# A change to a kernel

A Trainium2 kernel in Tile. Each change is traced through the code before it is run; then its result is given, and at the end why.

## The inputs

From the reference program:

~~~python
D_MODEL = 2048
BATCH = 1
SEQ = 256
DEPTH = 1
DEC_BATCH = 8
DEC_SEQ = 1
PAST_LEN = 2048
PAGE_SIZE = 128
D_MIX = D_MODEL
D_A = D_MIX // 2
D_B = D_MIX - D_A
H_A = 4
DK = D_A // H_A
DV = D_A // H_A
G_B = 8
CONV_W = 3
D_FF = 5504
CHUNK = 64
GATE_CAP = 15.0
EPS = 1e-6
D_IN_TOT = 4 * D_A + 2 * H_A + 3 * D_B
kernel_name = "hymba_mlstm_shortconv_macaron_step"
_drawn_inputs = setup_inputs
def setup_inputs(seed: int = 0) -> dict:
    key = jax.random.key(seed)
    ks = iter(jax.random.split(key, 32))
    f32 = jnp.float32
    def nrm(shape, scale):
        return jax.random.normal(next(ks), shape, f32) * scale
    def gain(shape):
        return 1.0 + nrm(shape, 0.05)
    b_in = jax.random.normal(next(ks), (DEPTH, H_A), f32) * 0.1
    b_fg = 3.0 + jax.random.normal(next(ks), (DEPTH, H_A), f32) * 0.1
    return {
        "x_prompt": nrm((BATCH, SEQ, D_MODEL), 1.0),
        "x_sample": nrm((DEC_BATCH, DEC_SEQ, D_MODEL), 1.0),
        "state_mlstm_C": nrm((DEPTH, DEC_BATCH, H_A, DK, DV), 0.1),
        "state_mlstm_n": nrm((DEPTH, DEC_BATCH, H_A, DK), 0.1),
        "state_mlstm_m": nrm((DEPTH, DEC_BATCH, H_A), 1.0),
        "state_conv": nrm((DEPTH, DEC_BATCH, CONV_W - 1, D_B), 1.0),
        "norm_ffn1": gain((DEPTH, D_MODEL)),
        "ffn1_gate": nrm((DEPTH, D_MODEL, D_FF), D_MODEL ** -0.5),
        "ffn1_up": nrm((DEPTH, D_MODEL, D_FF), D_MODEL ** -0.5),
        "ffn1_down": nrm((DEPTH, D_FF, D_MODEL), D_FF ** -0.5),
        "norm_mix": gain((DEPTH, D_MODEL)),
        "w_in": nrm((DEPTH, D_MODEL, D_IN_TOT), D_MODEL ** -0.5),
        "b_gates": jnp.concatenate([b_in, b_fg], axis=-1),
        "conv_w": nrm((DEPTH, CONV_W, D_B), CONV_W ** -0.5),
        "conv_b": nrm((DEPTH, D_B), 0.02),
        "norm_mlstm": gain((DEPTH, D_A)),
        "norm_conv": gain((DEPTH, D_B)),
        "w_out": nrm((DEPTH, D_MIX, D_MODEL), D_MIX ** -0.5),
        "norm_ffn2": gain((DEPTH, D_MODEL)),
        "ffn2_gate": nrm((DEPTH, D_MODEL, D_FF), D_MODEL ** -0.5),
        "ffn2_up": nrm((DEPTH, D_MODEL, D_FF), D_MODEL ** -0.5),
        "ffn2_down": nrm((DEPTH, D_FF, D_MODEL), D_FF ** -0.5),
        "norm_final": gain((D_MODEL,)),
    }
def setup_inputs(seed=0):
    import zlib
    import numpy as np
    out = dict(_drawn_inputs(seed))
    spreads = {}
    factors = {'conv_b': 4.82, 'norm_mlstm': 3.775, 'norm_ffn2': 3.65}
    for name, (base, spread) in spreads.items():
        noise = np.random.default_rng([zlib.crc32(name.encode()), seed]).standard_normal(out[name].shape)
        drawn = base * np.exp(spread * noise) if base else spread * noise
        out[name] = __import__('jax').numpy.asarray(drawn.astype(out[name].dtype))
    for name, factor in factors.items():
        out[name] = (out[name] * factor).astype(out[name].dtype)
    return out
~~~

## The kernel

This version passes the check below.

~~~python
from contextlib import ExitStack
import concourse.bass as bass
import concourse.tile as tile
from concourse import mybir
from concourse.masks import make_identity
from concourse._compat import with_exitstack
F32 = mybir.dt.float32
F32R = mybir.dt.float32r
AF = mybir.ActivationFunctionType
ALU = mybir.AluOpType
D = 2048
KB = D // 128
SEQ = 256
NS = 8
T = SEQ + NS
DFF = 5504
NFB = DFF // 128
HALVES = (range(0, 22), range(22, NFB))
DA = 1024
NH = 4
HD = 256
EPS = 1e-6
CAP = 15.0
RS = {n: (2.0 * n) ** (-1.0 / 3.0) for n in (D, HD, 128)}
WK = 8
AHEAD = 3
FIRST = [(0, 1), (1, 1)] + [(k, 2) for k in range(2, KB, 2)]
V_N1, V_MIX, V_N2, V_FIN = 0, 16, 32, 48
V_ML, V_NC, V_CB, V_CW = 64, 72, 80, 88
NV = 112
Q, K, V, O, GB, GC, XC = (8 * i for i in range(7))
def head_blocks(hd):
    return [p + 2 * hd + i for p in (Q, K, V) for i in range(2)]
def conv_blocks(cb):
    return [GC + cb, XC + cb, GB + cb]
MIX_ORDER = "h0 c0 h1 c1 h2 c2 h3 c3 c4 c5 c6 c7 o0 o1 o2 o3 o4 o5 o6 o7".split()
def mix_blocks(item):
    n = int(item[1])
    return {"h": head_blocks, "c": conv_blocks, "o": lambda ob: [O + ob]}[item[0]](n)
def weight_plan(a):
    plan = []
    def add(key, src, n, m=128):
        parts = -(-n // WK)
        cut = [n * i // parts for i in range(parts + 1)]
        for k0, k1 in zip(cut, cut[1:]):
            plan.append((key, src[:, k0:k1, :], k1 - k0, m, False))
    def ffn(layer, first):
        gu, d = a[f"w{layer}gu"], a[f"w{layer}d"]
        for half, blocks in enumerate(HALVES):
            for j in blocks:
                if j >= first:
                    add((layer, "g", j), gu[j, 0], KB)
                    add((layer, "u", j), gu[j, 1], KB)
            for db in range(KB):
                b0, b1 = blocks[0], blocks[-1] + 1
                add((layer, "d", half, db), d[db][:, b0:b1, :], b1 - b0)
    four = a["w1gu"][0:2].rearrange("j g p k m -> p (j g) k m")
    for k0, n in FIRST:
        plan.append(("four", four[:, :, k0 : k0 + n, :], 4 * n, 128, True))
    ffn("1", 2)
    add("gates", a["wg"], KB, 64)
    for item in MIX_ORDER:
        for b in mix_blocks(item):
            add(("in", b), a["win"][b], KB)
    for db in range(KB):
        add(("out", db), a["wout"][db], KB)
    ffn("2", 0)
    return plan
@with_exitstack
def hymba_step(ctx: ExitStack, tc: tile.TileContext, a: dict):
    nc = tc.nc
    PSUM = bass.MemoryType.PSUM
    const = ctx.enter_context(tc.tile_pool(name="const", bufs=1))
    hpool = ctx.enter_context(tc.tile_pool(name="hpool", bufs=1))
    xpool = ctx.enter_context(tc.tile_pool(name="xpool", bufs=1))
    wpool = ctx.enter_context(tc.tile_pool(name="wpool", bufs=3))
    tmp = ctx.enter_context(tc.tile_pool(name="tmp", bufs=2))
    psum = ctx.enter_context(tc.tile_pool(name="psum", bufs=4, space=PSUM))
    vecs = const.tile([128, NV], F32, name="vecs")
    h = []
    hpair = []
    for kb in range(0, KB, 2):
        t = hpool.tile([128, 2, T], F32, name=f"h{kb}", tag=f"h{kb}")
        hpair.append(t)
        h += [t[:, 0, :], t[:, 1, :]]
    bg = const.tile([64, 1], F32, name="bg")
    nc.gpsimd.dma_start(bg, a["bg"])
    ctx.enter_context(tc.manual_schedule())
    nc.sync.dma_start(vecs, a["vecs"])
    warm = const.tile([128, 1], F32, name="warm")
    nc.vector.memset(warm, 0.0)
    nc.scalar.copy(warm, warm)
    ones = const.tile([128, 128], F32, name="ones")
    nc.vector.memset(ones, 1.0)
    zeros = const.tile([128, SEQ], F32, name="zeros")
    nc.vector.memset(zeros, 0.0)
    eps = {}
    for n, s in RS.items():
        eps[n] = const.tile([128, 1], F32, name=f"eps{n}")
        nc.vector.memset(eps[n], EPS / (s * s))
    ident = const.tile([128, 128], F32, name="ident")
    make_identity(nc, ident)
    plan = weight_plan(a)
    ready = []
    def fetch():
        if not plan:
            return
        key, src, n, m, four = plan.pop(0)
        raw = wpool.tile([128, WK, 128], F32, tag="wraw", name="wraw", bufs=4)[:, :n, :m]
        dst = raw.rearrange("p (f k) m -> p f k m", f=4) if four else raw
        nc.sync.dma_start(dst, src)
        hi = wpool.tile([128, WK, 128], F32R, tag="whi", name="whi", bufs=AHEAD + 1)
        nc.scalar.copy(hi[:, :n, :m], raw)
        lo = wpool.tile([128, WK, 128], F32R, tag="wlo", name="wlo", bufs=AHEAD + 1)
        nc.vector.tensor_tensor(
            lo[:, :n, :m], raw, hi[:, :n, :m].bitcast(F32), op=ALU.subtract
        )
        ready.append((key, hi, lo, n))
    seq, agenda = [0], {}
    def at(delta, fn, *args):
        agenda.setdefault(int(seq[0]) + delta, []).append((fn, args))
    def tick(step=None):
        if step is None:
            seq[0] = int(seq[0]) + 1
        else:
            seq[0] += step
        for fn, args in agenda.pop(seq[0], []):
            fn(*args)
    def bank():
        return psum.tile([128, 512], F32, tag="ps", name="ps", bufs=8)
    def three(ps, wh, wl, xk, first, last):
        nc.tensor.matmul(ps, wh, xk[:, 0, :], start=first, stop=False)
        nc.tensor.matmul(ps, wh, xk[:, 1, :], start=False, stop=False)
        nc.tensor.matmul(ps, wl, xk[:, 0, :], start=False, stop=last)
    def product(key, x, order, m=128):
        tick()
        ps = bank()[:m, :T]
        k, half = 0, 0.5
        while k < len(order):
            while plan and len(ready) < AHEAD:
                fetch()
            got, hi, lo, n = ready.pop(0)
            assert got == key, (got, key)
            for i in range(n):
                three(
                    ps, hi[:, i, :m], lo[:, i, :m], x[order[k]], k == 0, k == len(order) - 1
                )
                k += 1
            fetch()
            tick(half)
            half = 0
        return ps
    def products4(x, ahead):
        ps = [bank()[:, :T] for _ in range(4)]
        ahead(FIRST[0])
        fetch()
        for g, (k0, n) in enumerate(FIRST):
            if g + 1 < len(FIRST):
                ahead(FIRST[g + 1])
                fetch()
            else:
                while len(ready) < AHEAD + 1:
                    fetch()
            _, hi, lo, _ = ready.pop(0)
            for k in range(n):
                for j in range(4):
                    three(
                        ps[j], hi[:, n * j + k, :], lo[:, n * j + k, :], x[k0 + k],
                        k0 + k == 0, k0 + k == KB - 1,
                    )
        return ps
    def t264(tag, bufs=2, p=128):
        return tmp.tile([p, T], F32, tag=tag, name=tag, bufs=bufs)
    def split(dst, src, gain=None):
        if gain is None:
            nc.scalar.copy(dst[:, 0, :], src)
            nc.vector.tensor_tensor(
                dst[:, 1, :], src, dst[:, 0, :].bitcast(F32), op=ALU.subtract
            )
        else:
            nc.scalar.activation(dst[:, 0, :], src, AF.Copy, scale=gain)
            nc.vector.scalar_tensor_tensor(
                dst[:, 1, :], src, gain, dst[:, 0, :].bitcast(F32),
                op0=ALU.mult, op1=ALU.subtract,
            )
    def rsqrt(out, ssum, n):
        s = RS[n]
        y = t264("rs_y", 1)
        w = ssum.shape[-1]
        nc.scalar.activation(
            y[:, :w], ssum, AF.Abs_reciprocal_sqrt, bias=eps[n], scale=1.0 / (n * s * s)
        )
        q = t264("rs_q", 1)
        nc.vector.scalar_tensor_tensor(
            q[:, :w], y[:, :w], -1.0, y[:, :w], op0=ALU.mult, op1=ALU.mult
        )
        nc.vector.scalar_tensor_tensor(
            q[:, :w], ssum, n * EPS, q[:, :w], op0=ALU.add, op1=ALU.mult
        )
        nc.vector.scalar_tensor_tensor(
            out, q[:, :w], 3.0 * n * s * s, y[:, :w], op0=ALU.add, op1=ALU.mult
        )
    def column_sums(*src):
        ps = bank()[:, : src[0].shape[-1]]
        for i, s in enumerate(src):
            nc.tensor.matmul(ps, ones, s, start=(i == 0), stop=(i == len(src) - 1))
        return ps
    class Norm:
        def __init__(self, tag, col):
            self.tag, self.col, self.x, self.acc = tag, col, [None] * KB, None
        def block(self, kb, by_dve=False):
            self.cut(kb)
            self.square(kb, by_dve)
        def cut(self, kb):
            x = xpool.tile([128, 2, T], F32R, tag=f"x{kb}", name=f"x{self.tag}{kb}")
            split(x, h[kb], vecs[:, self.col + kb : self.col + kb + 1])
            self.x[kb] = x
            return x
        def square(self, kb, by_dve=False):
            eng = nc.vector if by_dve else nc.gpsimd
            if self.acc is None:
                self.acc = t264("acc", 1)
                eng.tensor_tensor(self.acc, h[kb], h[kb], op=ALU.mult)
            else:
                sq = t264("sq")
                eng.tensor_tensor(sq, h[kb], h[kb], op=ALU.mult)
                nc.gpsimd.tensor_tensor(self.acc, self.acc, sq, op=ALU.add)
        def finish(self, *rest):
            self.r = t264("rstd", 1)
            rsqrt(self.r, column_sums(self.acc, *rest), D)
    def ffn(layer, norm, done, start=None):
        with tc.tile_pool(name=f"act_{norm.tag}", bufs=1) as apool:
            first = True
            for half, blocks in enumerate(HALVES):
                act = {}
                for i, j in enumerate(blocks):
                    if start is not None and j < 2:
                        if j == 0:
                            ps4 = start()
                        pg, pu = ps4[2 * j : 2 * j + 2]
                    else:
                        pg = product((layer, "g", j), norm.x, range(KB))
                        pu = None
                    if first:
                        norm.finish()
                        first = False
                    zg = t264("ta")
                    nc.vector.tensor_tensor(zg, pg, norm.r, op=ALU.mult)
                    sg = t264("tb")
                    nc.scalar.activation(sg, zg, AF.Silu)
                    if pu is None:
                        pu = product((layer, "u", j), norm.x, range(KB))
                    zu = t264("tc")
                    nc.vector.tensor_tensor(zu, pu, norm.r, op=ALU.mult)
                    nc.vector.tensor_tensor(zu, zu, sg, op=ALU.mult)
                    t = apool.tile([128, 2, T], F32R, tag=f"a{i}", name=f"a{i}")
                    split(t, zu)
                    act[j] = t
                for db in range(KB):
                    ps = product((layer, "d", half, db), act, list(blocks))
                    nc.vector.scalar_tensor_tensor(
                        h[db], ps, 0.5, h[db], op0=ALU.mult, op1=ALU.add
                    )
                    if half == 1:
                        done(db)
    n1 = Norm("1", V_N1)
    def ahead(part):
        k0, n = part
        nc.sync.dma_start(
            hpair[k0 // 2][:, k0 % 2 : k0 % 2 + n, :], a["xt"][:, k0 : k0 + n, :]
        )
        for kb in range(k0, k0 + n):
            n1.block(kb, kb % 2 == 0)
    nm = Norm("m", V_MIX)
    ffn("1", n1, nm.block, lambda: products4(n1.x, ahead))
    n2 = Norm("2", V_N2)
    mix(tc, a, nm, n2, h, dict(
        const=const, tmp=tmp, psum=psum, ident=ident, ones=ones, zeros=zeros, vecs=vecs, bg=bg,
        product=product, split=split, rsqrt=rsqrt, column_sums=column_sums, t264=t264,
        bank=bank, at=at, tick=tick,
    ))
    nf = Norm("f", V_FIN)
    def done(kb):
        gain = vecs[:, V_FIN + kb : V_FIN + kb + 1]
        if kb < KB - 1:
            nf.square(kb)
            nc.scalar.activation(h[kb], h[kb], AF.Copy, scale=gain)
        else:
            sq = t264("sq")
            nc.vector.tensor_tensor(sq, h[kb], h[kb], op=ALU.mult)
            nf.finish(sq)
            nc.scalar.activation(h[kb], h[kb], AF.Copy, scale=gain)
    ffn("2", n2, done)
    for kb in range(KB):
        nc.vector.tensor_tensor(h[kb], h[kb], nf.r, op=ALU.mult)
        if kb < 2:
            nc.sync.dma_start(a["yt"][:, kb, :], h[kb])
        elif kb % 2:
            nc.sync.dma_start(a["yt"][:, kb - 1 : kb + 1, :], hpair[kb // 2])
def mix(tc, a, nm, n2, h, e):
    nc = tc.nc
    const, tmp, psum, vecs, zeros, ones = (
        e["const"], e["tmp"], e["psum"], e["vecs"], e["zeros"], e["ones"])
    ident, bg = e["ident"], e["bg"]
    product, split, rsqrt, column_sums, t264 = (
        e["product"], e["split"], e["rsqrt"], e["column_sums"], e["t264"])
    bank, at, tick = e["bank"], e["at"], e["tick"]
    all_k = range(KB)
    def project(b, out=None, tag="ta"):
        ps = product(("in", b), nm.x, all_k)
        z = out if out is not None else t264(tag)
        nc.vector.tensor_tensor(z, ps, nm.r, op=ALU.mult)
        return z
    outer = ExitStack()
    keep = outer.enter_context(tc.tile_pool(name="keep", bufs=1))
    x3 = [None] * 16
    for cb in range(8):
        x3[8 + cb] = keep.tile([128, 2, T], F32R, tag=f"yb{cb}", name=f"yb{cb}")
    ha = [keep.tile([128, 2, T], F32, tag=f"ha{i}", name=f"ha{i}") for i in range(NH)]
    inner = ExitStack()
    mp = inner.enter_context(tc.tile_pool(name="mixp", bufs=1))
    psg = product("gates", nm.x, all_k, m=64)
    nm.finish()
    zg = t264("ta", p=64)
    nc.vector.tensor_tensor(zg, psg, nm.r[:64], op=ALU.mult)
    bg15 = const.tile([64, 1], F32, name="bg15")
    nc.vector.tensor_scalar_mul(bg15, bg, 1.0 / CAP)
    gl = mp.tile([64, T], F32, name="gl")
    la, lb, lc = (t264(tag, p=64) for tag in ("tb", "tc", "yc"))
    f = slice(32, 64)
    rows = mp.tile([8, 2 * HD + 2], F32, tag="r", name="rows")
    rows = rows[:4, : 2 * SEQ].rearrange("p (j t) -> p j t", j=2)
    drows = tc.dram_tile([4, 2, SEQ], F32, name="drows")
    icol = mp.tile([128, 2, 4], F32, name="icol")
    sm = mp.tile([8, 6, 4], F32, name="sm")
    mi, ms, si, wi, em, rd = (sm[:, i, :] for i in range(6))
    m0 = mp.tile([8, 4], F32, name="m0")
    nc.gpsimd.dma_start(m0, a["m0"])
    buf = mp.tile([128, 8, NS, 2], F32, name="buf")
    nc.gpsimd.dma_start(buf, a["conv0"])
    cvp = mp.tile([128, 8, 2], F32, name="cvp")
    cvs = mp.tile([128, 8, NS, 2], F32, name="cvs")
    def gates_cap():
        nc.scalar.activation(zg, zg, AF.Tanh, bias=bg15, scale=1.0 / CAP)
        nc.vector.tensor_scalar_mul(gl, zg, CAP)
        nc.scalar.activation(la[f], gl[f], AF.Abs)
        nc.scalar.activation(la[f], la[f], AF.Exp, scale=-1.0)
    def gates_log():
        nc.vector.tensor_scalar_add(lb[f], la[f], 2.0)
        nc.vector.reciprocal(lb[f], lb[f])
        nc.vector.tensor_tensor(la[f], la[f], lb[f], op=ALU.mult)
        nc.vector.tensor_tensor(lb[f], la[f], la[f], op=ALU.mult)
        nc.vector.tensor_scalar_mul(lc[f], lb[f], 1.0 / 15.0)
    def gates_series():
        for n in (13, 11, 9, 7, 5, 3):
            nc.vector.scalar_tensor_tensor(
                lc[f], lc[f], 1.0 / n, lb[f], op0=ALU.add, op1=ALU.mult
            )
    def gates_rows():
        nc.vector.scalar_tensor_tensor(lc[f], lc[f], 1.0, la[f], op0=ALU.add, op1=ALU.mult)
        nc.vector.tensor_scalar_min(lb[f], gl[f], 0.0)
        nc.vector.scalar_tensor_tensor(gl[f], lc[f], -2.0, lb[f], op0=ALU.mult, op1=ALU.add)
        nc.vector.tensor_copy(rows[:, 0, :], gl[32:36, :SEQ])
        nc.vector.tensor_tensor_scan(
            rows[:, 1, :], rows[:, 0, :], gl[0:4, :SEQ], 0.0, op0=ALU.add, op1=ALU.max
        )
        nc.gpsimd.dma_start(drows, rows)
        nc.gpsimd.dma_start(a["m_p"], rows[:, 1, SEQ - 1 : SEQ])
    def gates_by_token():
        pst = bank()
        for sb in range(2):
            nc.tensor.transpose(
                pst[:, 64 * sb : 64 * sb + 64], gl[:, 128 * sb : 128 * sb + 128], ident[:64, :64]
            )
        nc.tensor.transpose(pst[:8, 128:192], gl[:, SEQ:T], ident[:64, :64])
        nc.vector.tensor_copy(
            icol, pst[:, 0:128].rearrange("p (s c) -> p s c", s=2)[:, :, 0:4]
        )
        gs = mp.tile([8, 64], F32, name="gs")
        nc.vector.tensor_copy(gs, pst[:8, 128:192])
        nc.vector.tensor_tensor(mi, gs[:, 32:36], m0, op=ALU.add)
        nc.vector.tensor_tensor(ms, mi, gs[:, 0:4], op=ALU.max)
        nc.vector.tensor_tensor(si, mi, ms, op=ALU.subtract)
        nc.vector.tensor_tensor(wi, gs[:, 0:4], ms, op=ALU.subtract)
        nc.scalar.activation(sm[:, 2:4, :], sm[:, 2:4, :], AF.Exp)
        nc.scalar.activation(em, ms, AF.Exp, scale=-1.0)
        nc.gpsimd.dma_start(a["m_s"], ms)
    for n, fn in enumerate((gates_cap, gates_log, gates_series, gates_rows, gates_by_token)):
        at(n + 1, fn)
    class Head:
        def __init__(self, hd):
            self.hd = hd
            self.n = mp.tile([8, HD], F32, tag="n", name="n")
            nc.gpsimd.dma_start(self.n, a["n0"][:, hd])
            at(4, self.load_decays)
            at(5, self.mask_log_f)
            at(6, self.decays)
            at(7, self.mask_decays)
            qkv = []
            for n, b in enumerate(head_blocks(hd)):
                t = mp.tile([128, T], F32, tag=f"qkv{n}", name="qkv", bufs=2)
                qkv.append(project(b, out=t))
            self.q, self.k, self.v = qkv[:2], qkv[2:4], qkv[4:]
            at(1, self.samples)
            at(2, self.scores)
            at(3, self.by_token)
            at(4, self.outputs)
            at(5, self.state)
            self.rb, self.c = [], []
            for n in range(4):
                at(3.5 + n, self.sample_update, n)
                at(4.5 + n, self.sample_output, n)
                at(2 + n, self.sample_rows, n)
                at(2 + n, self.sample_state, n)
            at(9, self.squares)
            at(10, self.norm)
        def load_decays(self):
            self.bc = mp.tile([128, 2, SEQ], F32, tag="bc", name="bc", bufs=1)
            nc.gpsimd.dma_start(self.bc, drows[self.hd].partition_broadcast(128))
        def mask_log_f(self):
            self.ex = []
            for sb in range(2):
                w = SEQ - 128 * sb
                x = mp.tile([128, w], F32, tag=f"ex{sb}", name="ex", bufs=2)
                nc.gpsimd.affine_select(
                    x, self.bc[:, 0, 128 * sb :], pattern=[[1, w]], compare_op=ALU.is_gt,
                    fill=0.0, base=0, channel_multiplier=-1,
                )
                self.ex.append(x)
        def decays(self):
            for sb, x in enumerate(self.ex):
                w = SEQ - 128 * sb
                nc.vector.tensor_tensor_scan(
                    x, x, zeros[:, :w], icol[:, sb, self.hd : self.hd + 1],
                    op0=ALU.add, op1=ALU.add,
                )
                nc.vector.tensor_tensor(x, x, self.bc[:, 1, 128 * sb :], op=ALU.subtract)
                nc.scalar.activation(x, x, AF.Exp)
            self.emb = mp.tile([128, SEQ], F32, tag="emb", name="emb", bufs=2)
            nc.scalar.activation(self.emb, self.bc[:, 1, :], AF.Exp, scale=-1.0)
        def mask_decays(self):
            for sb, x in enumerate(self.ex):
                nc.gpsimd.affine_select(
                    x, x, pattern=[[1, SEQ - 128 * sb]], compare_op=ALU.is_ge,
                    fill=0.0, base=0, channel_multiplier=-1,
                )
        def scores(self):
            ps = bank()
            for sb in range(2):
                w = SEQ - 128 * sb
                for i in range(2):
                    nc.tensor.matmul(
                        ps[:, 256 * sb : 256 * sb + w],
                        self.k[i][:, 128 * sb : 128 * sb + 128], self.q[i][:, 128 * sb : SEQ],
                        start=(i == 0), stop=(i == 1),
                    )
            self.p = []
            for sb in range(2):
                w = SEQ - 128 * sb
                t = mp.tile([128, w], F32, tag=f"p{sb}", name="p")
                nc.vector.scalar_tensor_tensor(
                    t, ps[:, 256 * sb : 256 * sb + w], 1.0 / 16.0, self.ex[sb],
                    op0=ALU.mult, op1=ALU.mult,
                )
                self.p.append(t)
        def by_token(self):
            pk, pv = bank(), bank()
            for sb in range(2):
                for i in range(2):
                    c = slice(256 * sb + 128 * i, 256 * sb + 128 * i + 128)
                    s = slice(128 * sb, 128 * sb + 128)
                    nc.tensor.transpose(pk[:, c], self.k[i][:, s], ident)
                    nc.tensor.transpose(pv[:, c], self.v[i][:, s], ident)
            self.vt = vt = mp.tile([128, 2, HD + 1], F32, tag="vt", name="vt")
            nc.gpsimd.memset(vt[:, :, HD : HD + 1], 1.0)
            self.kt = kt = mp.tile([128, 2, HD], F32, tag="kt", name="kt")
            for sb in range(2):
                w = SEQ - 128 * sb
                nc.vector.tensor_scalar(
                    kt[:, sb, :], pk[:, 256 * sb : 256 * sb + 256],
                    self.ex[sb][:, w - 1 : w], 1.0 / 16.0, op0=ALU.mult, op1=ALU.mult,
                )
            nc.scalar.copy(vt[:, :, :HD], pv.rearrange("p (s c) -> p s c", s=2))
        def outputs(self):
            pn, pd = bank(), bank()
            for sb in range(2):
                nc.tensor.matmul(
                    pd[:, 128 * sb : 256], ones, self.p[sb], start=(sb == 0), stop=(sb == 1)
                )
            for eb in range(2):
                for sb in range(2):
                    nc.tensor.matmul(
                        pn[:, 256 * eb + 128 * sb : 256 * eb + 256],
                        self.vt[:, sb, 128 * eb : 128 * eb + 128], self.p[sb],
                        start=(sb == 0), stop=(sb == 1),
                    )
            den = mp.tile([128, SEQ], F32, tag="den", name="den")
            nc.scalar.activation(den, pd[:, :SEQ], AF.Abs)
            nc.vector.tensor_tensor(den, den, self.emb, op=ALU.max)
            nc.vector.reciprocal(den, den)
            for eb in range(2):
                nc.vector.tensor_tensor(
                    ha[self.hd][:, eb, :SEQ], pn[:, 256 * eb : 256 * eb + 256], den, op=ALU.mult
                )
        def state(self):
            co = mp.tile([128, 2, HD + 1], F32, tag="co", name="co")
            for db in range(2):
                pc = bank()
                for sb in range(2):
                    nc.tensor.matmul(
                        pc[:, : HD + 1], self.kt[:, sb, 128 * db : 128 * db + 128],
                        self.vt[:, sb, :], start=(sb == 0), stop=(sb == 1),
                    )
                nc.scalar.copy(co[:, db, :], pc[:, : HD + 1])
            nc.gpsimd.dma_start(a["c_p"][:, self.hd], co)
        def samples(self):
            hd, pq = self.hd, bank()
            for i in range(2):
                nc.tensor.transpose(
                    pq[:8, 128 * i : 128 * i + 128], self.q[i][:, SEQ:T], ident
                )
                nc.tensor.transpose(
                    pq[:8, 256 + 128 * i : 384 + 128 * i], self.k[i][:, SEQ:T], ident
                )
            self.vs = vs = mp.tile([128, 2, NS], F32, tag="vs", name="vs", bufs=2)
            for i in range(2):
                nc.gpsimd.tensor_copy(vs[:, i, :], self.v[i][:, SEQ:T])
            r = mp.tile([8, 2 * HD + 2], F32, tag="r", name="r")
            nc.vector.tensor_copy(r[:, :HD], pq[:8, :HD])
            nc.vector.tensor_scalar(
                r[:, HD : 2 * HD], pq[:8, HD : 2 * HD], wi[:, hd : hd + 1], 1.0 / 16.0,
                op0=ALU.mult, op1=ALU.mult,
            )
            nn = self.n
            nc.vector.scalar_tensor_tensor(
                nn, nn, si[:, hd : hd + 1], r[:, HD : 2 * HD], op0=ALU.mult, op1=ALU.add
            )
            junk = mp.tile([128, HD], F32, tag="jk", name="jk")[:8]
            rdh = rd[:, hd : hd + 1]
            nc.vector.scalar_tensor_tensor(
                junk, nn, 1.0, r[:, :HD], op0=ALU.mult, op1=ALU.mult, accum_out=rdh
            )
            nc.vector.tensor_scalar(mi[:, hd : hd + 1], rdh, -1.0, None, op0=ALU.mult)
            nc.vector.tensor_tensor(rdh, rdh, mi[:, hd : hd + 1], op=ALU.max)
            nc.vector.tensor_tensor(rdh, rdh, em[:, hd : hd + 1], op=ALU.max)
            nc.vector.reciprocal(r[:, 2 * HD + 1 : 2 * HD + 2], rdh)
            nc.vector.tensor_copy(r[:, 2 * HD : 2 * HD + 1], si[:, hd : hd + 1])
            self.dr = tc.dram_tile([8, 2 * HD + 2], F32, name=f"dr{hd}")
            nc.gpsimd.dma_start(self.dr, r)
            nc.gpsimd.dma_start(a["n_s"][:, hd], nn)
        def sample_state(self, n):
            c = mp.tile([128, 2, 2, HD], F32, tag="cs", name="cs", bufs=3)
            nc.gpsimd.dma_start(
                c, a["c0"][2 * n : 2 * n + 2, self.hd].rearrange("b p e d -> p b e d")
            )
            self.c.append(c)
        def sample_rows(self, n):
            rb = mp.tile([128, 2, 2 * HD + 2], F32, tag="rb", name="rb", bufs=3)
            nc.gpsimd.dma_start(rb, self.dr[2 * n : 2 * n + 2].partition_broadcast(128))
            self.rb.append(rb)
        def sample_update(self, n):
            rb, c = self.rb[n], self.c[n]
            for b in range(2):
                wk = rb[:, b, HD : 2 * HD]
                vk = mp.tile([128, HD], F32, tag="vk", name="vk", bufs=2)
                for eb, out in enumerate((vk, wk)):
                    nc.scalar.activation(
                        out, wk, AF.Copy, scale=self.vs[:, eb, 2 * n + b : 2 * n + b + 1]
                    )
                nc.scalar.activation(
                    c[:, b], c[:, b], AF.Copy, scale=rb[:, b, 2 * HD : 2 * HD + 1]
                )
                for eb, add in enumerate((vk, wk)):
                    nc.gpsimd.tensor_tensor(c[:, b, eb], c[:, b, eb], add, op=ALU.add)
        def sample_output(self, n):
            rb, c = self.rb[n], self.c[n]
            nc.gpsimd.dma_start(
                a["c_s"][2 * n : 2 * n + 2, self.hd].rearrange("b p e d -> p b e d"), c
            )
            num = mp.tile([128, 2, 2], F32, tag="num", name="num", bufs=2)
            jk = mp.tile([128, HD], F32, tag="jk", name="jk", bufs=1)
            for b in range(2):
                for eb in range(2):
                    nc.vector.scalar_tensor_tensor(
                        jk, c[:, b, eb, :], 1.0, rb[:, b, :HD], op0=ALU.mult, op1=ALU.mult,
                        accum_out=num[:, eb, b : b + 1],
                    )
            for eb in range(2):
                nc.vector.tensor_tensor(
                    ha[self.hd][:, eb, SEQ + 2 * n : SEQ + 2 * n + 2], num[:, eb, :],
                    rb[:, :, 2 * HD + 1], op=ALU.mult,
                )
        def squares(self):
            x = ha[self.hd]
            self.sq, sq1 = t264("rs"), t264("rs_q", 1)
            for i, t in enumerate((self.sq, sq1)):
                nc.gpsimd.tensor_tensor(t, x[:, i, :], x[:, i, :], op=ALU.mult)
            nc.gpsimd.tensor_tensor(self.sq, self.sq, sq1, op=ALU.add)
        def norm(self):
            x, rs = ha[self.hd], t264("rs")
            rsqrt(rs, column_sums(self.sq), HD)
            for i in range(2):
                nc.vector.tensor_tensor(x[:, i, :], x[:, i, :], rs, op=ALU.mult)
    def conv(cb):
        zc = project(GC + cb, tag="ta")
        zx = project(XC + cb, tag="tb")
        u = mp.tile([128, SEQ + 2 + 3 * NS], F32, tag="u", name="u", bufs=2)
        us = u[:, SEQ + 2 :].rearrange("p (b j) -> p b j", j=3)
        nc.gpsimd.memset(u[:, 0:2], 0.0)
        nc.vector.tensor_tensor(u[:, 2 : SEQ + 2], zc[:, :SEQ], zx[:, :SEQ], op=ALU.mult)
        nc.gpsimd.tensor_copy(us[:, :, 0:2], buf[:, cb])
        nc.vector.tensor_tensor(us[:, :, 2], zc[:, SEQ:], zx[:, SEQ:], op=ALU.mult)
        nc.gpsimd.tensor_copy(cvp[:, cb, :], u[:, SEQ : SEQ + 2])
        nc.gpsimd.tensor_copy(cvs[:, cb], us[:, :, 1:3])
        y = t264("yc")
        for dst, tap in (
            (y[:, :SEQ], lambda j: u[:, j : j + SEQ]),
            (y[:, SEQ:], lambda j: us[:, :, j]),
        ):
            col = lambda j: vecs[:, V_CW + 8 * j + cb : V_CW + 8 * j + cb + 1]
            nc.scalar.activation(
                dst, tap(0), AF.Identity, bias=vecs[:, V_CB + cb : V_CB + cb + 1], scale=col(0)
            )
            for j in (1, 2):
                nc.vector.scalar_tensor_tensor(
                    dst, tap(j), col(j), dst, op0=ALU.mult, op1=ALU.add
                )
        zb = project(GB + cb, tag="tc")
        nc.vector.tensor_tensor(y, y, zb, op=ALU.mult)
        sq = t264("sq")
        nc.gpsimd.tensor_tensor(sq, y, y, op=ALU.mult)
        def norm():
            rs = t264("rs")
            rsqrt(rs, column_sums(sq), 128)
            nc.vector.scalar_tensor_tensor(
                y, y, vecs[:, V_NC + cb : V_NC + cb + 1], rs, op0=ALU.mult, op1=ALU.mult
            )
            split(x3[8 + cb], y)
        at(3, norm)
    def gate(ob):
        zo = project(O + ob, tag="ta")
        so = t264("tb")
        nc.scalar.activation(so, zo, AF.Sigmoid)
        t = ha[ob // 2][:, ob % 2, :]
        nc.vector.scalar_tensor_tensor(
            t, t, vecs[:, V_ML + ob : V_ML + ob + 1], so, op0=ALU.mult, op1=ALU.mult
        )
    last = max(i for i, item in enumerate(MIX_ORDER) if item[0] != "o") + 1
    for item in MIX_ORDER[:last]:
        {"h": Head, "c": conv, "o": gate}[item[0]](int(item[1]))
    nc.gpsimd.dma_start(a["conv_p"], cvp)
    nc.gpsimd.dma_start(a["conv_s"], cvs)
    inner.close()
    with tc.tile_pool(name="x3a", bufs=1, reuse_waits="tile") as x3p:
        def cut(ob):
            x3[ob] = x3p.tile([128, 2, T], F32R, tag=f"xa{ob}", name=f"xa{ob}")
            split(x3[ob], ha[ob // 2][:, ob % 2, :])
        tail = [int(item[1]) for item in MIX_ORDER[last:]]
        for ob in range(8):
            if ob not in tail:
                at(1, cut, ob)
        for ob in tail:
            gate(ob)
            cut(ob)
        order = list(range(8, 16)) + list(range(8))
        for db in range(KB):
            ps = product(("out", db), x3, order)
            nc.vector.tensor_tensor(h[db], h[db], ps, op=ALU.add)
            n2.block(db)
    outer.close()
def _f(x):
    import numpy as np
    return np.ascontiguousarray(x)
def _blocks(w, cols=128):
    k, n = w.shape
    return _f(w.reshape(k // 128, 128, n // cols, cols).transpose(2, 1, 0, 3))
def _cols(v):
    return v.reshape(-1, 128).T
def kernel(**inputs):
    import numpy as np
    import concourse.bacc as bacc
    from concourse.bass_utils import run_bass_kernel_spmd
    i = {k: np.asarray(v) for k, v in inputs.items()}
    arrays = {}
    x = np.concatenate([i["x_prompt"].reshape(SEQ, D), i["x_sample"].reshape(NS, D)], 0)
    arrays["xt"] = _f(x.T.reshape(KB, 128, T).transpose(1, 0, 2))
    for n in "12":
        g, u = _blocks(i[f"ffn{n}_gate"][0]), _blocks(i[f"ffn{n}_up"][0])
        arrays[f"w{n}gu"] = np.stack([g, u], 1)
        arrays[f"w{n}d"] = _blocks(i[f"ffn{n}_down"][0])
    w = i["w_in"][0]
    g0, c0 = 4 * DA, 4 * DA + 2 * NH
    wg = np.zeros((D, 64), w.dtype)
    wg[:, 0:4], wg[:, 32:36] = w[:, g0 : g0 + 4], w[:, g0 + 4 : c0]
    arrays["wg"] = _blocks(wg, 64)[0]
    arrays["win"] = _blocks(np.concatenate([w[:, :g0], w[:, c0:]], 1))
    order = list(range(8, 16)) + list(range(8))
    wo = i["w_out"][0].reshape(KB, 128, D)[order].reshape(D, D)
    arrays["wout"] = _blocks(wo)
    bg = np.zeros((64, 1), w.dtype)
    bg[0:4, 0], bg[32:36, 0] = i["b_gates"][0, :4], i["b_gates"][0, 4:]
    arrays["bg"] = bg
    arrays["vecs"] = _f(np.concatenate(
        [_cols(i["norm_ffn1"][0]), _cols(i["norm_mix"][0]), _cols(i["norm_ffn2"][0]),
         _cols(i["norm_final"]), _cols(i["norm_mlstm"][0]), _cols(i["norm_conv"][0]),
         _cols(i["conv_b"][0])] + [_cols(i["conv_w"][0, j]) for j in range(3)], 1))
    arrays["c0"] = _f(
        i["state_mlstm_C"][0].reshape(NS, NH, HD, 2, 128).transpose(0, 1, 4, 3, 2))
    arrays["n0"] = _f(i["state_mlstm_n"][0])
    arrays["m0"] = _f(i["state_mlstm_m"][0])
    arrays["conv0"] = _f(i["state_conv"][0].reshape(NS, 2, 8, 128).transpose(3, 2, 0, 1))
    outs = {
        "yt": (128, KB, T), "c_p": (128, NH, 2, HD + 1), "m_p": (NH, 1), "conv_p": (128, 8, 2),
        "c_s": (NS, NH, 128, 2, HD), "n_s": (NS, NH, HD), "m_s": (NS, NH),
        "conv_s": (128, 8, NS, 2),
    }
    nc = bacc.Bacc("TRN2", target_bir_lowering=False, num_devices=1)
    feed, aps = {}, {}
    for name, arr in arrays.items():
        feed[f"in_{name}"] = arr
        aps[name] = nc.dram_tensor(f"in_{name}", arr.shape, F32, kind="ExternalInput").ap()
    for name, shape in outs.items():
        aps[name] = nc.dram_tensor(f"out_{name}", shape, F32, kind="ExternalOutput").ap()
    with tile.TileContext(nc) as tc:
        hymba_step(tc, aps)
    got = run_bass_kernel_spmd(nc, [feed], core_ids=[0]).results[0]
    o = {name: np.asarray(got[f"out_{name}"]).reshape(shape) for name, shape in outs.items()}
    y = o["yt"].transpose(2, 1, 0).reshape(T, D)
    cp = o["c_p"].transpose(1, 2, 0, 3).reshape(NH, HD, HD + 1)
    cs = o["c_s"].transpose(0, 1, 4, 3, 2).reshape(NS, NH, HD, HD)
    return (
        _f(y[:SEQ].reshape(1, SEQ, D)),
        _f(y[SEQ:].reshape(NS, 1, D)),
        _f(cp[None, None, :, :, :HD]),
        _f(cp[None, None, :, :, HD]),
        _f(o["m_p"].reshape(1, 1, NH)),
        _f(o["conv_p"].transpose(2, 1, 0).reshape(1, 1, 2, DA)),
        _f(cs[None]),
        _f(o["n_s"][None]),
        _f(o["m_s"][None]),
        _f(o["conv_s"].transpose(2, 3, 1, 0).reshape(1, NS, 2, DA)),
    )
~~~

## The check

Each version is built for the chip and then run in the instruction-level simulator with its race detector on. The run must end, and the outputs must be finite and agree with the reference within bounds. A version can fail by a data race, a semaphore race, a deadlock, NaN or inf, wrong values, a read of memory that it has not written, or a refusal by the build. The simulator fills memory that was never written with NaN and refuses most reads of bytes that still belong to an earlier tile. Tile gives a tile its slot at its first write; tiles of one tag take their slots in the order in which the code first writes them, while other ready work may be reordered; a deadlock over slots is found when the kernel is built.

## Change 1, to the kernel above

~~~diff
--- before.py
+++ after.py
@@ -33,7 +33,7 @@
     return [p + 2 * hd + i for p in (Q, K, V) for i in range(2)]
 def conv_blocks(cb):
     return [GC + cb, XC + cb, GB + cb]
-MIX_ORDER = "h0 c0 h1 c1 h2 c2 h3 c3 c4 c5 c6 c7 o0 o1 o2 o3 o4 o5 o6 o7".split()
+MIX_ORDER = "h0 c0 o0 o1 h1 c1 o2 o3 h2 c2 o4 o5 h3 c3 c4 c5 c6 c7 o6 o7".split()
 def mix_blocks(item):
     n = int(item[1])
     return {"h": head_blocks, "c": conv_blocks, "o": lambda ob: [O + ob]}[item[0]](n)
@@ -317,6 +317,8 @@
     for cb in range(8):
         x3[8 + cb] = keep.tile([128, 2, T], F32R, tag=f"yb{cb}", name=f"yb{cb}")
     ha = [keep.tile([128, 2, T], F32, tag=f"ha{i}", name=f"ha{i}") for i in range(NH)]
+    so = {}
+    normed = set()
     inner = ExitStack()
     mp = inner.enter_context(tc.tile_pool(name="mixp", bufs=1))
     psg = product("gates", nm.x, all_k, m=64)
@@ -408,12 +410,12 @@
             at(5, self.state)
             self.rb, self.c = [], []
             for n in range(4):
-                at(3.5 + n, self.sample_update, n)
-                at(4.5 + n, self.sample_output, n)
+                at(3.5 + 1.5 * n, self.sample_update, n)
+                at(4.5 + 1.5 * n, self.sample_output, n)
                 at(2 + n, self.sample_rows, n)
-                at(2 + n, self.sample_state, n)
-            at(9, self.squares)
-            at(10, self.norm)
+                at(1 + n, self.sample_state, n)
+            at(10.5, self.squares)
+            at(12, self.norm)
         def load_decays(self):
             self.bc = mp.tile([128, 2, SEQ], F32, tag="bc", name="bc", bufs=1)
             nc.gpsimd.dma_start(self.bc, drows[self.hd].partition_broadcast(128))
@@ -601,6 +603,10 @@
             rsqrt(rs, column_sums(self.sq), HD)
             for i in range(2):
                 nc.vector.tensor_tensor(x[:, i, :], x[:, i, :], rs, op=ALU.mult)
+            normed.add(self.hd)
+            for ob in (2 * self.hd, 2 * self.hd + 1):
+                if ob in so:
+                    gated(ob)
     def conv(cb):
         zc = project(GC + cb, tag="ta")
         zx = project(XC + cb, tag="tb")
@@ -639,13 +645,16 @@
         at(3, norm)
     def gate(ob):
         zo = project(O + ob, tag="ta")
-        so = t264("tb")
-        nc.scalar.activation(so, zo, AF.Sigmoid)
+        so[ob] = keep.tile([128, T], F32, tag="so", name="so", bufs=2)
+        nc.scalar.activation(so[ob], zo, AF.Sigmoid)
+        if ob // 2 in normed:
+            gated(ob)
+    def gated(ob):
         t = ha[ob // 2][:, ob % 2, :]
         nc.vector.scalar_tensor_tensor(
-            t, t, vecs[:, V_ML + ob : V_ML + ob + 1], so, op0=ALU.mult, op1=ALU.mult
-        )
-    last = max(i for i, item in enumerate(MIX_ORDER) if item[0] != "o") + 1
+            t, t, vecs[:, V_ML + ob : V_ML + ob + 1], so[ob], op0=ALU.mult, op1=ALU.mult
+        )
+    last = 1 + max(i for i, item in enumerate(MIX_ORDER) if item[0] != "o")
     for item in MIX_ORDER[:last]:
         {"h": Head, "c": conv, "o": gate}[item[0]](int(item[1]))
     nc.gpsimd.dma_start(a["conv_p"], cvp)
~~~

### Trace

1. The hunks, in order.
 - `MIX_ORDER`: the `o` items move between the heads and `o6 o7` stay last. It drives the order of products and the weight plan.
 - `so = {}`, `normed = set()`: Python state only.
 - `Head.__init__` delays: `sample_update` 3.5+1.5n, `sample_output` 4.5+1.5n, `sample_state` 1+n, `squares` 10.5, `norm` 12. Tags touched in time include `cs` (3 slots), `rb` (3 slots), `rs`, `rs_q`, `ha`.
 - `Head.norm`: adds to `normed` and calls `gated`.
 - `gate`: the sigmoid goes to a `keep` tile, tag `so`, bufs=2; the multiply moves to `gated`.
 - `last`: the same value, written differently.

2. Are all the delays ever reached? `product` does `tick()`, which sets the count to an integer, and then `tick(half)` with 0.5 once, then 0. The visited times are n and n+0.5. Updates at 3.5, 5, 6.5, 8 and outputs at 4.5, 6, 7.5, 9 all fall on that grid, as do 10.5 and 12. `at` uses `int(seq[0]) + delta`, so every key is hit and nothing is silently dropped.

3. Timeline, numbering the gates product 1. h0 uses products 2..7, c0 8..10, o0 11, o1 12, h1 13..18, c1 19..21, o2 22, o3 23, h2 24..29, c2 30..32, o4 33, o5 34, h3 35..40, c3..c7 41..55, o6 56, o7 57, and the first `out` 58. `weight_plan` walks the same `MIX_ORDER` through `mix_blocks`, so `assert got == key` holds.

4. Does `gated` run before the sigmoid or before the norm? Head 0 registers at base 7, so its norm is at 19; `so[0]` and `so[1]` are written after products 11 and 12. Head 1's norm is at 30, with `so[2]`, `so[3]` from 22 and 23. Head 2's is at 41, with `so[4]`, `so[5]` from 33 and 34. Head 3's is at 52, and o6, o7 come at 56 and 57 with 3 already in `normed`, so they multiply at once. Each block is gated once, after its norm.

5. Are two `so` slots enough? `so[2]` at 22 follows `gated(0)` at 19, `so[4]` at 33 follows 30, and `so[6]` at 56 follows 41. Every reuse comes after the previous tile's last read in the code.

6. Names: `gated` is defined in `mix` before the loop builds a Head, and `so[ob] = ...` does not rebind `so`. In `gated` both tensor inputs of the Vector instruction are [128, 264] SBUF tiles from partition 0, and the `vecs` column is an fp32 per-partition scalar. The operands are legal.

7. Is there space? In bytes per partition, rounding tiles to 32: const 2688, h 16896, x 33792, weights 12·4096 = 49152, tmp 16·1056 = 16896; sum 119424. `keep` is 12·2112 + 2·1056 = 27456, giving 146880. `mixp`: gl 1056, r 2080, icol 32, sm 96, m0 32, buf 512, cvp 64, cvs 512, n 1024, qkv 12672, bc 2048, ex 3072, emb 2048, p 1536, vt 2080, kt 2048, den 1024, co 2080, vs 128, jk 1024, cs 12288, rb 12384, vk 2048, num 64, u 2304, gs 256; sum 64512. The total is 211392. The Trainium skill's page on SBUF gives about 208 KiB usable, about 212,800, so about 1400 bytes remain. It fits by that figure, narrowly.

8. `squares` to `norm`: the held `rs` tile spans 17.5–19, 28.5–30, 39.5–41 and 50.5–52. Conv norms fall at 13, 24, 35, 46, 49, 52, 55, 58. At 52 the head's entry was registered before c5's, so the head's two `rs` tiles come first. The last `sample_output` is at delta 9, before `squares` at 10.5, so `ha` is complete. This closes.

9. `inner.close()` comes after product 55. Head 3's last `mixp` use is its output at 49. `cut(0..5)` runs at 56, after gating; `x3[15]` is split at 58, inside the `tick()` ahead of the first `out` matmul. No read of a closed or unwritten tile follows.

10. `rb`, 3 slots: the rows of head 0 are written at 9, 10, 11, 12. The fourth needs the slot of `rb[0]`, last read by output 0 at 11.5. The write at 12 comes after it. For the next reuse, head 1's first `rb` at 20 follows output 1 at 13.

11. `cs`, 3 slots: `mp.tile([128, 2, 2, HD], F32, tag="cs", name="cs", bufs=3)` is followed at once by its first write, a `nc.gpsimd.dma_start`. With `at(1 + n, ...)` head 0 writes c0, c1, c2, c3 at 8, 9, 10, 11. Does c3 find a free slot at 11? c0 is updated at 10.5, but `sample_output(0)` stands at 7 + 4.5 = 11.5. There `nc.gpsimd.dma_start(a["c_s"]..., c)` and the Vector sums read c0. So c3's first write stands in the code before c0's last readers. In the earlier code c3 was at delta 5 and output 0 at 4.5, so the slot had been given back in order.

12. Can the order be mended? The body runs under `ctx.enter_context(tc.manual_schedule())`, and the half-tick agenda places each instruction by hand. If the order written is kept, the c3 load sits on the GpSimd queue waiting for c0's release, and that release needs the c0 store, which is later on the same queue. The skill's PSUM page calls GpSimd's queue strict FIFO, so the store cannot pass the load. Each waits on the other, in head 0 already, and the other heads have the same deltas. If the scheduler were free to move the ready store ahead, the circle would open, since that store does not depend on c3. The printed lines do not show how `manual_schedule` treats a blocked slot.

13. Could an earlier release break the circle instead? c0 is the oldest `cs` tile, c1 and c2 are not yet finished at 11, and no fourth slot exists. Only output 0 frees one.

14. Weighing: gating, `so`, `rb`, `rs`, the closing of the pool and the operands close; space is tight but adds up. The remaining fault is `cs`, three slots for four loads with the fourth half a tick before the first is given back. With the hand-made order kept, a slot deadlock is expected when the kernel is built. The doubt left is whether the builder may hoist the ready store.

Verdict before the run: it deadlocks (chance of passing: 24 in 100).

### Result

The version deadlocked.

~~~text
DeadlockException: Deadlock detected!
Tile cs_9552 (needed by I-9553, InstDMACopy from kernel.py::555) is waiting for a slot of tag 'cs' (without tag= or offset=, a tile's tag is its name) of pool 'mixp' (bufs=3); all of that tag's slots are held by cs_9283, cs_9359, cs_9456.
Tile wraw_9925 (needed by I-9926, InstDMACopy from kernel.py::111) is waiting for a slot of tag 'wraw' (without tag= or offset=, a tile's tag is its name) of pool 'wpool' (bufs=4); all of that tag's slots are held by wraw_9766, wraw_9808, wraw_9841, wraw_9880.
If the tiles on a line above must be live at the same time, raise bufs= for their tag or give some of them another tag.
  line 733, in kernel: with tile.TileContext(nc) as tc:
~~~

## Trying a fix

Step 11 found this fault: the waiting `cs_9552` is likely head 0's c3, due at 11, and `cs_9283`, `cs_9359`, `cs_9456` are c0 to c2, with c0 released only at 11.5. The `wraw_9925` line likely follows from that stall. Only the fourth load must move.

~~~diff
--- before.py
+++ after.py
@@ -414,5 +414,5 @@
                 at(4.5 + 1.5 * n, self.sample_output, n)
                 at(2 + n, self.sample_rows, n)
-                at(1 + n, self.sample_state, n)
+                at(1 + n + n // 3, self.sample_state, n)
             at(10.5, self.squares)
             at(12, self.norm)
~~~

Loads now fall at deltas 1, 2, 3 and 5. The fourth follows `sample_output(0)` at 4.5 and precedes its update at 8; the next head's loads start after output 3 at 9. The first three keep their earlier times, and no bytes are added, whereas a fourth slot would need 4096 with about 1400 free. The new gating and `so` reuse remain untested beyond the stall, but their order closes in the code. Chance of passing: 88 in 100.

The patched version passed the check.

The run confirms that moving the fourth load clears the stall and that no second failure lay behind it; the patched version was not run on a chip. The patch cures the fault. It gives up the fourth load's earlier start, which the three slots cannot hold; the first three loads keep theirs. The `so` reuse, the gating and the space passed together with the rest, and no run tested one of them alone.

## Why change 1 failed

The rule is that the first write of a tile must stand after every reader of the tile whose slot it takes that would otherwise be held behind that write, as the store of c0 is held behind the fourth load on the GpSimd queue. Tile's slot at first write and the placement under `tc.manual_schedule()` give it. Before the change the fourth load stood at delta 5 and the first output at 4.5, which protected these lines.

On a chip. The build stops while the instructions are being ordered, so no program exists and nothing reaches a chip.

The trace in hindsight. The forecast of a deadlock was right, and by the real cause; step 11 decided it. Step 12 left open whether the ready store would be moved ahead of the blocked load, and the result settles that it was not. Step 7's conclusion, that the tiles fit, agrees with the patched version, which has the same tiles and was built; the run does not confirm the sum itself.

To carry over. When loads into a tag with few slots are moved earlier, or their readers later, in a hand-ordered schedule, and the tag's tiles are given back in order, place the first write of tile n+bufs against the last reader of tile n on one time line, half ticks included.
